# A change to a kernel

A Trainium2 kernel in Tile. Each change is traced through the code before it is run; then its result is given, and at the end why.

## The inputs

From the reference program:

~~~python
D_MODEL = 2048
BATCH = 1
SEQ = 256
DEPTH = 2
N_A = DEPTH // 2
N_B = DEPTH - N_A
EPS = 1e-6
D_FF = 4 * D_MODEL
GLA_HEADS = 4
GLA_DK = (D_MODEL // 2) // GLA_HEADS
GLA_DV = D_MODEL // GLA_HEADS
GLA_GATE_RANK = 16
GLA_GATE_TAU = 16.0
GLA_CHUNK = 64
GLA_QK = GLA_HEADS * GLA_DK
GLA_VV = GLA_HEADS * GLA_DV
GLA_IN = 2 * GLA_QK + 2 * GLA_VV + GLA_GATE_RANK
SWA_HEAD_DIM = 64
SWA_Q_HEADS = D_MODEL // SWA_HEAD_DIM
SWA_KV_HEADS = SWA_Q_HEADS // 8
SWA_GROUP = SWA_Q_HEADS // SWA_KV_HEADS
SWA_WINDOW = 128
SWA_BLOCK = 128
kernel_name = "yoco_gla_swa_sink_hybrid"
_drawn_inputs = setup_inputs
def setup_inputs(seed: int = 0) -> dict:
    key = jax.random.key(seed)
    ks = jax.random.split(key, 20)
    n = jax.random.normal
    f = jnp.float32
    D = D_MODEL
    kvw = SWA_KV_HEADS * SWA_HEAD_DIM
    return {
        "x": n(ks[0], (BATCH, SEQ, D), f),
        "norm_mix": 1.0 + 0.02 * n(ks[1], (DEPTH, D), f),
        "norm_mlp": 1.0 + 0.02 * n(ks[2], (DEPTH, D), f),
        "mlp_w1": n(ks[3], (DEPTH, D, D_FF), f) * D ** -0.5,
        "mlp_w2": n(ks[4], (DEPTH, D_FF, D), f) * D_FF ** -0.5,
        "a_w_in": n(ks[5], (N_A, D, GLA_IN), f) * D ** -0.5,
        "a_w_g2": n(ks[6], (N_A, GLA_GATE_RANK, GLA_QK), f) * GLA_GATE_RANK ** -0.5,
        "a_b_g": 0.1 * n(ks[7], (N_A, GLA_QK), f),
        "a_g_o": 1.0 + 0.02 * n(ks[8], (N_A, GLA_DV), f),
        "a_w_o": n(ks[9], (N_A, GLA_VV, D), f) * GLA_VV ** -0.5,
        "kv_norm": 1.0 + 0.02 * n(ks[10], (D,), f),
        "kv_w_k": n(ks[11], (D, kvw), f) * D ** -0.5,
        "kv_w_v": n(ks[12], (D, kvw), f) * D ** -0.5,
        "kv_g_k": 1.0 + 0.02 * n(ks[13], (SWA_HEAD_DIM,), f),
        "b_w_q": n(ks[14], (N_B, D, SWA_Q_HEADS * SWA_HEAD_DIM), f) * D ** -0.5,
        "b_g_q": 1.0 + 0.02 * n(ks[15], (N_B, SWA_HEAD_DIM), f),
        "b_sinks": 0.5 * n(ks[16], (N_B, SWA_Q_HEADS), f),
        "b_w_o": n(ks[17], (N_B, SWA_Q_HEADS * SWA_HEAD_DIM, D), f) * D ** -0.5,
    }
def setup_inputs(seed=0):
    import zlib
    import numpy as np
    out = dict(_drawn_inputs(seed))
    spreads = {}
    factors = {'a_g_o': 5.132, 'kv_norm': 8.0, 'kv_g_k': 8.0, 'b_g_q': 8.0, 'b_sinks': 34.54}
    for name, (base, spread) in spreads.items():
        noise = np.random.default_rng([zlib.crc32(name.encode()), seed]).standard_normal(out[name].shape)
        drawn = base * np.exp(spread * noise) if base else spread * noise
        out[name] = __import__('jax').numpy.asarray(drawn.astype(out[name].dtype))
    for name, factor in factors.items():
        out[name] = (out[name] * factor).astype(out[name].dtype)
    return out
~~~

## The kernel

This version passes the check below.

~~~python
from contextlib import ExitStack
import concourse.bass as bass
import concourse.tile as tile
from concourse import mybir
from concourse.masks import make_identity
from concourse._compat import with_exitstack
F32 = mybir.dt.float32
F32R = mybir.dt.float32r
I32 = mybir.dt.int32
AF = mybir.ActivationFunctionType
ALU = mybir.AluOpType
AX = mybir.AxisListType
PSUM = bass.MemoryType.PSUM
P = 128
T = 256
NT = T // P
D = 2048
KT = D // P
C = 512
NC4 = D // C
FF = 8192
EPS = 1e-6
H = 4
DK = 256
DV = 512
RANK = 16
TAU = 16.0
GLR0 = 6144
LEVELS = (64, 32, 16, 8, 4, 2, 1)
HD = 64
GRP = 8
NEG = -1.0e30
WS = 3
WHL = 4
WPRI = 60
QPRI = 100
LV = 2
RS = 4
MX = 2
SQ = (2, 2)
ATT = (5, 3), (10, 8), (11, 10)
ATT_LAST = (5, 3), (10, 8), (11, 10)
@with_exitstack
def yoco_kernel(ctx: ExitStack, tc: tile.TileContext, x, norms, mlp_w1, mlp_w2, a_w_in, a_w_g2, a_b_g, a_g_o, a_w_o,
                kv_w_k, kv_w_v, kv_g_k, b_w_q, b_g_q, b_sinks, b_w_o, out):
    nc = tc.nc
    const = ctx.enter_context(tc.tile_pool(name="const", bufs=1))
    xp = ctx.enter_context(tc.tile_pool(name="xp", bufs=NC4 + 1))
    actp = ctx.enter_context(tc.tile_pool(name="actp", bufs=8))
    wp = ctx.enter_context(tc.tile_pool(name="wp", bufs=2))
    sm = ctx.enter_context(tc.tile_pool(name="sm", bufs=2))
    psA = ctx.enter_context(tc.tile_pool(name="psA", bufs=4, space=PSUM))
    psT = ctx.enter_context(tc.tile_pool(name="psT", bufs=2, space=PSUM))
    psM = ctx.enter_context(tc.tile_pool(name="psM", bufs=2, space=PSUM))
    due, now = {}, [0]
    def later(n, fn):
        due.setdefault(now[0] + n, []).append(fn)
    def tick():
        now[0] += 1
        for fn in due.pop(now[0], ()):
            fn()
    def mm(o, l, r, start=True, stop=True, **kw):
        nc.tensor.matmul(o, lhsT=l, rhs=r, start=start, stop=stop, **kw)
    ident = const.tile([P, P], F32, name="ident")
    make_identity(nc, ident)
    identr = const.tile([P, P], F32R, name="identr")
    nc.vector.tensor_copy(out=identr, in_=ident)
    ones = const.tile([P, P], F32, name="ones")
    nc.gpsimd.memset(ones, 1.0)
    gT = const.tile([P, 5 * KT], F32, name="gT")
    with tc.high_priority(offset=WPRI):
        nc.sync.dma_start(out=gT, in_=norms)
    G_MIX0, G_MIX1, G_MLP0, G_MLP1, G_KV = (gT[:, KT * i:KT * (i + 1)] for i in range(5))
    warm = const.tile([P, 1], F32, name="warm")
    nc.scalar.copy(out=warm, in_=ones[:, 0:1])
    mhalf = const.tile([P, 8], F32, name="mhalf")
    nc.gpsimd.memset(mhalf, -0.5)
    def split_w(parts, step=4):
        ws = wp.tile([P, 4, C], F32, name="ws", tag="ws", bufs=WS)
        halves = [(wp.tile([P, 2, C], F32R, name="wh", tag="wh", bufs=WHL),
                   wp.tile([P, 2, C], F32R, name="wl", tag="wl", bufs=WHL)) for _ in range(2)]
        with tc.high_priority(offset=WPRI):
            for k in range(0, 4, step):
                ks = slice(k, k + step)
                o = 0
                for ap in parts:
                    n = ap.shape[1]
                    nc.sync.dma_start(out=ws[:, ks, o:o + n],
                                      in_=ap[k * P:(k + step) * P].rearrange("(k p) n -> p k n", p=P))
                    o += n
            n = min(step, 2)
            for k in range(0, 4, n):
                wh, wl = halves[k // 2]
                js, ks = slice(k % 2, k % 2 + n), slice(k, k + n)
                nc.scalar.copy(out=wh[:, js, :o], in_=ws[:, ks, :o])
                nc.vector.tensor_sub(out=wl[:, js, :o], in0=ws[:, ks, :o], in1=wh.bitcast(F32)[:, js, :o])
        return halves
    def piece(w, col, n=C):
        return lambda kq: [w[kq * C:(kq + 1) * C, col:col + n]]
    def gemm_mov(src, act, evac, step=4):
        accs = []
        def run(kq):
            if kq == 0:
                accs.extend(psA.tile([P, C], F32, name="acc", tag="acc") for _ in range(NT))
            halves = split_w(src(kq), step)
            ah, al = act[kq]
            for k in range(4):
                wh, wl = (w[:, k % 2] for w in halves[k // 2])
                for t in reversed(range(NT)):
                    tt = slice(t * P, (t + 1) * P)
                    st, sp = kq == 0 and k == 0, kq == 3 and k == 3
                    mm(accs[t], ah[:, k, tt], wh, st, False, skip_group_check=True)
                    mm(accs[t], ah[:, k, tt], wl, False, False, skip_group_check=True)
                    mm(accs[t], al[:, k, tt], wh, False, sp, skip_group_check=True)
                if k == 1:
                    tick()
            tick()
            if kq == 3:
                for t in reversed(range(NT)):
                    evac(t, accs[t])
        return run
    def gemm_sta(src, act, evac, widths=(P, P, P, P), step=4):
        nf = len(widths)
        accs = []
        def run(kq):
            if kq == 0:
                accs.extend(psA.tile([P, 2, T], F32, name="acc", tag="acc") for _ in range((nf + 1) // 2))
            halves = split_w(src(kq), step)
            ah, al = act[kq]
            for k in range(4):
                wh, wl = (w[:, k % 2] for w in halves[k // 2])
                for f in range(nf):
                    st, sp = kq == 0 and k == 0 and f % 2 == 0, kq == 3 and k == 3
                    o = accs[f // 2][:widths[f], f % 2, :]
                    fs = slice(f * P, f * P + widths[f])
                    mm(o, wh[:, fs], ah[:, k], st, False, skip_group_check=True)
                    mm(o, wl[:, fs], ah[:, k], False, False, skip_group_check=True)
                    mm(o, wh[:, fs], al[:, k], False, sp, skip_group_check=True)
                if k == 1:
                    tick()
            tick()
            if kq == 3:
                for b, acc in enumerate(accs):
                    evac(b, acc)
        return run
    def go_all(run):
        for kq in range(4):
            run(kq)
    def new_act():
        return (actp.tile([P, 4, T], F32R, name="ah", tag="ah"), actp.tile([P, 4, T], F32R, name="al", tag="al"))
    def scaled(act, kt, src, gcol):
        ah, al = act
        nc.scalar.activation(out=ah[:, kt], in_=src, func=AF.Copy, scale=gcol)
        nc.vector.scalar_tensor_tensor(out=al[:, kt], in0=src, scalar=gcol, in1=ah.bitcast(F32)[:, kt], op0=ALU.mult,
                                       op1=ALU.subtract)
    def rsqrt(o, v, src, mul, n):
        nc.vector.tensor_scalar(out=v, in0=src, scalar1=mul, scalar2=EPS, op0=ALU.mult, op1=ALU.add)
        nc.gpsimd.tensor_tensor(out=o, in0=v, in1=mhalf[:, :n], op=ALU.pow)
    def new_ss():
        return sm.tile([P, 2, T], F32, name="ss", tag="ss")
    def add_ss(ss, xt, first):
        if first:
            nc.gpsimd.tensor_mul(out=ss, in0=xt, in1=xt)
            return
        sq = sm.tile([P, 2, T], F32, name="sq", tag="sq")
        nc.gpsimd.tensor_mul(out=sq, in0=xt, in1=xt)
        nc.gpsimd.tensor_add(out=ss, in0=ss, in1=sq)
    def rstd_of(r, ss):
        ps = psM.tile([P, C], F32, name="rps", tag="ms")
        for t in range(NT):
            mm(ps[:, t:t + 1], ss[:, 0, t * P:(t + 1) * P], ones[:, 0:1])
        v = sm.tile([P, NT], F32, name="rv", tag="rv")
        rsqrt(r, v, ps[:, :NT], 1.0 / D, NT)
    def along(rb, r):
        ps = psM.tile([P, C], F32, name="rps", tag="ms")
        for t in range(NT):
            rw = sm.tile([P, P], F32, name="rw", tag="rw")
            nc.vector.tensor_scalar(out=rw, in0=ones, scalar1=r[:, t:t + 1], scalar2=None, op0=ALU.mult)
            mm(ps[:, t * P:(t + 1) * P], rw, ident)
        nc.scalar.copy(out=rb, in_=ps[:, :T])
    def twice(rb):
        return rb.rearrange("p (o n) -> p o n", o=1).broadcast_to([P, 2, T])
    xt = [xp.tile([P, 4, T], F32, name="xt", tag="xt") for c in range(NC4)]
    act0 = []
    def load_x(c):
        for k in range(0, 4, 2):
            r = c * C + k * P
            with tc.high_priority(offset=0 if (c, k) == (0, 2) else WPRI):
                nc.sync.dma_start(out=xt[c][:, k:k + 2], in_=x[r:r + 2 * P].rearrange("(k p) t -> p k t", p=P))
        act0.append(new_act())
        for kt in range(4):
            scaled(act0[c], kt, xt[c][:, kt], G_MIX0[:, c * 4 + kt:c * 4 + kt + 1])
        if c == 0:
            nc.scalar.activation(out=ssx, in_=xt[c], func=AF.Square)
        else:
            sq = actp.tile([P, 4, T], F32, name="sqx", tag="ah")
            nc.scalar.activation(out=sq, in_=xt[c], func=AF.Square)
            nc.gpsimd.tensor_add(out=ssx, in0=ssx, in1=sq)
    ssx = actp.tile([P, 4, T], F32, name="ssx", tag="al")
    ss = new_ss()
    rstd = sm.tile([P, NT], F32, name="rstd", tag="rstd")
    rb = sm.tile([P, T], F32, name="rb", tag="rb")
    rbq = sm.tile([P, T], F32, name="rbq", tag="rbq", bufs=1)
    rb4, rbq4 = (a.rearrange("p (o t n) -> p o t n", o=1, t=NT).broadcast_to([P, 2, NT, P]) for a in (rb, rbq))
    def rstd_x():
        nc.gpsimd.tensor_add(out=ss, in0=ssx[:, :2], in1=ssx[:, 2:])
        nc.gpsimd.tensor_add(out=ss[:, 0], in0=ss[:, 0], in1=ss[:, 1])
        later(6, lambda: rstd_of(rstd, ss))
        later(8, lambda: along(rb, rstd))
        later(8, lambda: nc.scalar.mul(out=rbq, in_=rb, mul=DK ** -0.5))
    ga = ExitStack()
    gp = ga.enter_context(tc.tile_pool(name="gp", bufs=1))
    g2 = ga.enter_context(tc.tile_pool(name="g2", bufs=2))
    cum = gp.tile([P, NT, P], F32, name="cum")
    nc.gpsimd.memset(cum, 1.0 / TAU)
    for t, sign in enumerate((1, -1)):
        nc.gpsimd.affine_select(out=cum[:, t], in_=cum[:, t], compare_op=ALU.is_ge, fill=0.0, base=0,
                                pattern=[[sign, P]], channel_multiplier=-sign)
    masks = {}
    for s in LEVELS:
        nb = P // (2 * s)
        m = gp.tile([P, NT, nb], F32, name=f"mask{s}")
        nc.gpsimd.memset(m, 1.0)
        for t in range(NT):
            nc.gpsimd.affine_select(out=m[:, t], in_=m[:, t], compare_op=ALU.is_ge, fill=0.0, base=-s * t,
                                    pattern=[[-2 * s, nb]], channel_multiplier=1)
            nc.gpsimd.affine_select(out=m[:, t], in_=m[:, t], compare_op=ALU.is_ge, fill=0.0, base=s * t + s - 1,
                                    pattern=[[2 * s, nb]], channel_multiplier=-1)
        masks[s] = m
    go = gp.tile([P, DV], F32, name="go")
    nc.gpsimd.dma_start(out=go, in_=a_g_o[0].rearrange("(o n) -> o n", o=1).broadcast_to([P, DV]))
    wg2 = gp.tile([P, 1024], F32, name="wg2")
    nc.gpsimd.dma_start(out=wg2[96:112, :], in_=a_w_g2[0])
    nc.gpsimd.dma_start(out=wg2[112:113, :], in_=a_b_g)
    zin = gp.tile([P, T], F32, name="zin")
    nc.gpsimd.memset(zin[96:128, :], 1.0)
    def evac_glr(b, acc):
        nc.vector.tensor_mul(out=zin[96:112, :], in0=acc[96:112, 0, :], in1=rb[96:112, :])
    la = [actp.tile([P, 1024], F32, name="la", tag="ah") for _ in range(NT)]
    bT, qT, kTt = ([actp.tile([P, NT, 4, P], F32, name=n, tag=tag) for _ in range(2)]
                   for n, tag in (("bT", "ah"), ("qT", "al"), ("kTt", "al")))
    AT = gp.tile([P, 3, H, P], F32, name="AT")
    nc.gpsimd.memset(AT, 0.0)
    def gate(t, hh):
        cs = slice(hh * C, (hh + 1) * C)
        zp = psM.tile([P, C], F32, name="zp", tag="ms")
        mm(zp, zin[96:113, t * P:(t + 1) * P], wg2[96:113, cs])
        e = g2.tile([P, C], F32, name="e", tag="og")
        nc.scalar.activation(out=e, in_=zp, func=AF.Abs)
        nc.scalar.activation(out=e, in_=e, func=AF.Exp, scale=-1.0)
        nc.scalar.activation(out=e, in_=e, func=AF.Ln, bias=1.0)
        nc.vector.scalar_tensor_tensor(out=la[t][:, cs], in0=zp, scalar=0.0, in1=e, op0=ALU.min, op1=ALU.subtract)
    def two(a, b):
        return a[:, :, 2 * b:2 * b + 2].rearrange("p t c n -> p c t n")
    def cumsum(c2):
        bp = psM.tile([P, 2, NT, P], F32, name="bp", tag="ms")
        for j in range(2):
            for t in range(NT):
                mm(bp[:, j, t, :], la[t][:, (2 * c2 + j) * P:(2 * c2 + j + 1) * P], cum[:, t])
        nc.scalar.copy(out=two(bT[c2 // 2], c2 % 2), in_=bp)
    def half(a, s, first, width):
        if width:
            o, ot, last = (0, s, [1, s]) if first else (s, -s, [1, s])
        else:
            o, ot, last = s - 1, 1, [0, s]
        return bass.AP(a.tensor, a.offset + o, [list(a.ap[0]), [4 * P + ot, NT], [2 * s, 4 * P // (2 * s)], last])
    def level(s, hp):
        b, q, k = bT[hp], qT[hp], kTt[hp]
        m = g2.tile([P, 2, 4 * P], F32, name="mlev", tag="mlev")
        mk = m[:, 0].rearrange("p (b t n) -> p t b n", t=NT, n=s)
        mq = m[:, 1].rearrange("p (t b n) -> p t b n", t=NT, n=s)
        ref = half(b, s, True, 0)
        nc.vector.tensor_sub(out=mq, in0=half(b, s, False, s), in1=ref)
        if s > 1:
            nc.gpsimd.tensor_sub(out=mk, in0=ref, in1=half(b, s, True, s))
            nc.scalar.activation(out=m, in_=m, func=AF.Exp)
            nc.gpsimd.tensor_mul(out=mk, in0=mk, in1=half(k, s, True, s))
        else:
            nc.scalar.activation(out=m[:, 1], in_=m[:, 1], func=AF.Exp)
            nc.gpsimd.tensor_copy(out=mk, in_=half(k, s, True, s))
        nc.vector.tensor_mul(out=mq, in0=mq, in1=half(q, s, False, s))
        later(LV, lambda: level_gram(s, hp, m))
    def level_gram(s, hp, m):
        nb = P // (2 * s)
        gp_ = psM.tile([P, 2, NT, nb, s], F32, name="gram", tag="ms")
        for h in range(2):
            for d in range(2):
                c = 2 * h + d
                mm(gp_[:, h].rearrange("p t b n -> p (t b n)"), m[:, 0, c * P:(c + 1) * P],
                   m[:, 1].rearrange("p (t c n) -> p t c n", t=NT, c=4)[:, :, c], d == 0, d == 1)
        for t in range(NT):
            dst = AT[:, t, 2 * hp:2 * hp + 2, :].rearrange("p h (b u n) -> p h b u n", u=2, n=s)[:, :, :, 1 - t]
            mk = masks[s][:, t].rearrange("p (o b q) -> p o b q", o=1, q=1).broadcast_to([P, 2, nb, s]).bitcast(I32)
            nc.vector.copy_predicated(out=dst, mask=mk, data=gp_[:, :, t])
    def diag(hp):
        gp_ = psM.tile([P, NT, 2, P], F32, name="gram", tag="ms")
        for t in range(NT):
            for h in range(2):
                for d in range(2):
                    mm(gp_[:, t, h], kTt[hp][:, t, 2 * h + d], qT[hp][:, t, 2 * h + d], d == 0, d == 1)
        mk = ident.rearrange("p (o n) -> p o n", o=1).broadcast_to([P, 2, P]).bitcast(I32)
        for t in range(NT):
            nc.vector.copy_predicated(out=AT[:, t, 2 * hp:2 * hp + 2], mask=mk, data=gp_[:, t])
    def cross(hp):
        b, q, k = bT[hp], qT[hp], kTt[hp]
        m = g2.tile([P, NT, 4, P], F32, name="mlev", tag="mlev")
        ref = b[:, 0, :, P - 1:P].broadcast_to([P, 4, P])
        nc.vector.tensor_sub(out=m[:, 0], in0=ref, in1=b[:, 0])
        nc.scalar.activation(out=m[:, 0], in_=m[:, 0], func=AF.Exp)
        nc.scalar.activation(out=m[:, 1], in_=b[:, 1], func=AF.Exp)
        nc.gpsimd.tensor_mul(out=m[:, 0], in0=m[:, 0], in1=k[:, 0])
        nc.vector.tensor_mul(out=m[:, 1], in0=m[:, 1], in1=q[:, 1])
        def gram():
            gp_ = psM.tile([P, 2, P], F32, name="gram", tag="ms")
            for h in range(2):
                for d in range(2):
                    mm(gp_[:, h], m[:, 0, 2 * h + d], m[:, 1, 2 * h + d], d == 0, d == 1)
            nc.scalar.copy(out=AT[:, 2, 2 * hp:2 * hp + 2], in_=gp_)
        later(LV, gram)
    w_in = a_w_in[0]
    def gemm_k(c, step=4):
        def evac_k(b, acc):
            def scale():
                nc.vector.tensor_mul(out=two(kTt[c], b), in0=acc.rearrange("p c (t n) -> p c t n", t=NT), in1=rb4)
            later(8 if c == 0 else 1, scale)
        return gemm_sta(piece(w_in, 1024 + c * C), act0, evac_k, step=step)
    def gemm_q(c):
        def evac_q(b, acc):
            nc.vector.tensor_mul(out=two(qT[c], b), in0=acc.rearrange("p c (t n) -> p c t n", t=NT), in1=rbq4)
        return gemm_sta(piece(w_in, c * C), act0, evac_q)
    def levels(hp):
        later(2, lambda: diag(hp))
        for i, s in enumerate(LEVELS):
            later(1 + 2 * i, lambda s=s: level(s, hp))
        later(1 + 2 * len(LEVELS), lambda: cross(hp))
    run = gemm_k(0, step=1)
    for c in range(NC4):
        load_x(c)
        if c == NC4 - 1:
            rstd_x()
        run(c)
    go_all(gemm_sta(piece(w_in, GLR0 - 96, 112), act0, evac_glr, widths=(112,)))
    for hh in range(2):
        for t in range(NT):
            later(1 + 2 * hh + t, lambda t=t, hh=hh: gate(t, hh))
    for c2 in range(4):
        later(7 + c2 + c2 // 2, lambda c2=c2: cumsum(c2))
    go_all(gemm_q(0))
    levels(0)
    go_all(gemm_k(1))
    go_all(gemm_q(1))
    levels(1)
    vs, gs = {}, {}
    def mix(h, t, act):
        op = psM.tile([P, DV], F32, name="op", tag="ms")
        if t == 0:
            mm(op, AT[:, 0, h], vs[h, 0])
        else:
            mm(op, AT[:, 2, h], vs[h, 0], True, False)
            mm(op, AT[:, 1, h], vs[h, 1], False, True)
        junk = sm.tile([P, C], F32, name="junk", tag="junk", bufs=1)
        ov = sm.tile([P, 2], F32, name="ov", tag="ov")
        nc.scalar.activation(out=junk, in_=op, func=AF.Square, accum_out=ov[:, 0:1])
        rsqrt(ov[:, 1:2], ov[:, 0:1], ov[:, 0:1], 1.0 / DV, 1)
        og = g2.tile([P, DV], F32, name="og", tag="og")
        nc.vector.scalar_tensor_tensor(out=og, in0=op, scalar=ov[:, 1:2], in1=gs[h, t], op0=ALU.mult, op1=ALU.mult)
        oh = g2.tile([P, DV], F32R, name="oh", tag="oh")
        ol = g2.tile([P, DV], F32R, name="ol", tag="ol")
        nc.scalar.copy(out=oh, in_=og)
        nc.gpsimd.tensor_sub(out=ol, in0=og, in1=oh.bitcast(F32))
        def flip():
            tt = slice(t * P, (t + 1) * P)
            for src, dst in ((oh, act[0]), (ol, act[1])):
                tp = psT.tile([P, 4, P], F32R, name="tp", tag="tp")
                for k in range(4):
                    nc.tensor.transpose(out=tp[:, k, :], in_=src[:, k * P:(k + 1) * P], identity=identr)
                nc.scalar.copy(out=dst[:, :, tt], in_=tp.bitcast(F32))
        later(MX, flip)
    acto = [None] * H
    def mix_head(h, t):
        if t == 0:
            acto[h] = new_act()
        mix(h, t, acto[h])
    for h in range(H):
        def evac_v(t, acc, h=h):
            v = g2.tile([P, DV], F32, name="v", tag="v", bufs=4)
            nc.scalar.activation(out=v, in_=acc, func=AF.Copy, scale=rstd[:, t:t + 1])
            vs[h, t] = v
        def evac_r(t, acc, h=h):
            g = g2.tile([P, DV], F32, name="g", tag="g", bufs=4)
            nc.scalar.activation(out=g, in_=acc, func=AF.Silu, scale=rstd[:, t:t + 1])
            nc.gpsimd.tensor_mul(out=g, in0=g, in1=go)
            gs[h, t] = g
        go_all(gemm_mov(piece(w_in, 2048 + h * C), act0, evac_v))
        go_all(gemm_mov(piece(w_in, 4096 + h * C), act0, evac_r))
        for t in range(NT):
            later(2 + t, lambda h=h, t=t: mix_head(h, t))
    def finish(ss, acts, gains, c, b):
        add_ss(ss, xt[c][:, 2 * b:2 * b + 2], c == 0 and b == 0)
        if c == NC4 - 1 and b == 1:
            nc.gpsimd.tensor_add(out=ss[:, 0], in0=ss[:, 0], in1=ss[:, 1])
        for a, g in zip(acts, gains):
            if b == 0:
                a.append(new_act())
            for kt in range(2 * b, 2 * b + 2):
                scaled(a[c], kt, xt[c][:, kt], g[:, c * 4 + kt:c * 4 + kt + 1])
    def residual(w, act, gains):
        ss = new_ss()
        acts = [[] for _ in gains]
        def gemm(c):
            def evac(b, acc):
                xs = xt[c][:, 2 * b:2 * b + 2]
                nc.vector.tensor_add(out=xs, in0=acc, in1=xs)
                finish(ss, acts, gains, c, b)
            return gemm_sta(piece(w, c * C), act, evac)
        runs = [gemm(c) for c in range(NC4)]
        for c, kq in ((0, 0), (0, 1), (1, 0), (1, 1), (0, 2), (1, 2)):
            runs[c](kq)
        assert not due
        for c, kq in ((0, 3), (1, 3)):
            runs[c](kq)
        for c in (2, 3):
            go_all(runs[c])
        return acts, ss
    (actm,), ss = residual(a_w_o[0], acto, (G_MLP0,))
    ga.close()
    def mlp(w1, w2, act, ss, gains):
        mx = ExitStack()
        mp = mx.enter_context(tc.tile_pool(name="mp", bufs=2))
        r = sm.tile([P, NT], F32, name="rstd", tag="rstd")
        rb = sm.tile([P, T], F32, name="rb", tag="rb")
        later(RS, lambda: rstd_of(r, ss))
        later(RS + 2, lambda: along(rb, r))
        rb2 = twice(rb)
        nss = new_ss() if gains else None
        acts = [[] for _ in gains]
        xold = {}
        for g in range(4):
            us = []
            for c in range(NC4):
                u = new_act()
                us.append(u)
                def evac_u(b, acc, u=u):
                    ah, al = u
                    bs = slice(2 * b, 2 * b + 2)
                    m = mp.tile([P, 2, T], F32, name="m", tag="m")
                    m2 = mp.tile([P, 2, T], F32, name="m2", tag="m2")
                    nc.scalar.activation(out=m, in_=acc, func=AF.Relu)
                    nc.gpsimd.tensor_mul(out=m, in0=m, in1=rb2)
                    nc.scalar.activation(out=ah[:, bs], in_=m, func=AF.Square)
                    nc.gpsimd.tensor_mul(out=m2, in0=m, in1=m)
                    nc.vector.tensor_sub(out=al[:, bs], in0=m2, in1=ah.bitcast(F32)[:, bs])
                go_all(gemm_sta(piece(w1, g * D + c * C), act, evac_u))
            for c in range(NC4):
                if gains:
                    def evac_x(b, acc, c=c):
                        xs = xt[c][:, 2 * b:2 * b + 2]
                        if g < 3:
                            nc.vector.tensor_add(out=xs, in0=acc, in1=xs)
                            return
                        if b == 0:
                            xold[c], xt[c] = xt[c], xp.tile([P, 4, T], F32, name="xt", tag="xt")
                        xo, xs = (a[c][:, 2 * b:2 * b + 2] for a in (xold, xt))
                        nc.vector.tensor_add(out=xs[:, :, :P], in0=acc[:, :, :P], in1=xo[:, :, :P])
                        nc.vector.tensor_add(out=xs[:, :, T - 1:P - 1:-1], in0=acc[:, :, P:], in1=xo[:, :, P:])
                        finish(nss, acts, gains, c, b)
                else:
                    def evac_x(b, acc, c=c):
                        xs = xt[c][:, 2 * b:2 * b + 2]
                        nc.vector.tensor_add(out=xs, in0=acc, in1=xs)
                        if g == 3:
                            r = c * C + 2 * b * P
                            nc.sync.dma_start(out=out[r:r + 2 * P].rearrange("(k p) t -> p k t", p=P), in_=xs)
                go_all(gemm_sta(piece(w2[g * D:(g + 1) * D], c * C), us, evac_x))
        mx.close()
        return acts, nss
    (actk, actq), ss = mlp(mlp_w1[0], mlp_w2[0], actm, ss, (G_KV, G_MIX1))
    rstd = sm.tile([P, NT], F32, name="rstd", tag="rstd")
    later(RS, lambda: rstd_of(rstd, ss))
    sa = ExitStack()
    sp = sa.enter_context(tc.tile_pool(name="sp", bufs=1))
    s2 = sa.enter_context(tc.tile_pool(name="s2", bufs=2))
    own = sp.tile([P, P], F32, name="own")
    nc.gpsimd.memset(own, 1.0)
    nc.gpsimd.affine_select(out=own, in_=own, compare_op=ALU.is_ge, fill=0.0, base=0, pattern=[[-1, P]],
                            channel_multiplier=1)
    bias0 = sp.tile([P, P], F32, name="bias0")
    nc.gpsimd.memset(bias0, 0.0)
    nc.gpsimd.affine_select(out=bias0, in_=bias0, compare_op=ALU.is_ge, fill=NEG, base=0, pattern=[[-1, P]],
                            channel_multiplier=1)
    ownT = sp.tile([P, P], F32, name="ownT")
    nc.gpsimd.memset(ownT, 1.0)
    nc.gpsimd.affine_select(out=ownT, in_=ownT, compare_op=ALU.is_ge, fill=0.0, base=0, pattern=[[1, P]],
                            channel_multiplier=-1)
    prevT = sp.tile([P, P], F32, name="prevT")
    nc.gpsimd.tensor_sub(out=prevT, in0=ones, in1=ownT)
    nsink = sp.tile([P, 32], F32, name="nsink")
    nc.gpsimd.dma_start(out=nsink, in_=b_sinks.broadcast_to([P, 32]))
    nc.gpsimd.tensor_scalar(out=nsink, in0=nsink, scalar1=-1.0, scalar2=None, op0=ALU.mult)
    gk = sp.tile([P, 2, HD], F32, name="gk")
    nc.gpsimd.dma_start(out=gk[:, 0], in_=kv_g_k.rearrange("(o n) -> o n", o=1).broadcast_to([P, HD]))
    nc.gpsimd.dma_start(out=gk[:, 1], in_=b_g_q.broadcast_to([P, HD]))
    gkq = sp.tile([P, 1, HD], F32, name="gkq")
    nc.vector.scalar_tensor_tensor(out=gkq[:, 0], in0=gk[:, 0], scalar=HD ** -0.5, in1=gk[:, 1], op0=ALU.mult,
                                   op1=ALU.mult)
    def rows(m, n):
        return m.rearrange("p (o n) -> p o n", o=1).broadcast_to([P, n, P])
    kh = sp.tile([P, 4, NT, P], F32R, name="kh")
    kl = sp.tile([P, 4, NT, P], F32R, name="kl")
    vv = sp.tile([P, NT, 4, HD], F32, name="vv")
    def head_norm(acc, n, t):
        sq = s2.tile([P, n, HD], F32, name="hsq", tag="hsq", bufs=1)
        nc.scalar.activation(out=sq, in_=acc, func=AF.Square, scale=rstd[:, t:t + 1])
        hv = s2.tile([P, 2, 8], F32, name="hv", tag="hv")
        nc.vector.tensor_reduce(out=hv[:, 0, :n], in_=sq, axis=AX.X, op=ALU.add)
        rsqrt(hv[:, 1, :n], hv[:, 0, :n], hv[:, 0, :n], 1.0 / HD, n)
        return hv[:, 1, :n]
    def flip(src, n, dst):
        for i in range(0, n, 4):
            tp = psT.tile([P, 4, P], F32R, name="tp", tag="tp")
            for j in range(4):
                nc.tensor.transpose(out=tp[:, j, :], in_=src(i + j), identity=identr)
            nc.scalar.copy(out=dst(i), in_=tp.bitcast(F32))
    def evac_kv(t, acc):
        a = acc.rearrange("p (h d) -> p h d", d=HD)
        rq = head_norm(a[:, 0:4], 4, t)
        rq = rq.rearrange("p (n o) -> p n o", o=1).broadcast_to([P, 4, HD])
        kn = s2.tile([P, 4, 1, HD], F32, name="kn", tag="kn")
        nc.vector.scalar_tensor_tensor(out=kn[:, :, 0], in0=a[:, 0:4], scalar=rstd[:, t:t + 1], in1=rq, op0=ALU.mult,
                                       op1=ALU.mult)
        nc.scalar.activation(out=vv[:, t], in_=a[:, 4:8], func=AF.Copy, scale=rstd[:, t:t + 1])
        nc.vector.tensor_mul(out=kn[:, :, 0], in0=kn[:, :, 0], in1=gkq.broadcast_to([P, 4, HD]))
        khl = s2.tile([P, 2, 4, 2, HD], F32R, name="khl", tag="qhl")
        kn2 = kn.broadcast_to([P, 4, 2, HD])
        nc.scalar.copy(out=khl[:, 0], in_=kn2)
        nc.vector.tensor_sub(out=khl[:, 1], in0=kn2, in1=khl.bitcast(F32)[:, 0])
        later(2 + t, lambda: flip(lambda i: khl[:, i // 4, i % 4].rearrange("p a d -> p (a d)"), 8,
                                  lambda i: (kh, kl)[i // 4][:, :, t]))
    go_all(gemm_mov(lambda kq: [kv_w_k[kq * C:(kq + 1) * C, :], kv_w_v[kq * C:(kq + 1) * C, :]], actk, evac_kv))
    acta = [None] * 4
    qTs = {}
    def evac_q2(g):
        def evac(t, acc):
            a = acc.rearrange("p (h d) -> p h d", d=HD)
            qhl = s2.tile([P, 8, 2, HD], F32R, name="qhl", tag="qhl")
            with tc.high_priority(offset=QPRI):
                nc.scalar.copy(out=qhl[:, :, 0], in_=a)
                nc.vector.tensor_sub(out=qhl[:, :, 1], in0=a, in1=qhl.bitcast(F32)[:, :, 0])
            f = s2.tile([P, 8], F32, name="f", tag="f")
            nc.gpsimd.tensor_mul(out=f, in0=head_norm(a, 8, t), in1=rstd[:, t:t + 1].broadcast_to([P, 8]))
            q = s2.tile([P, 8, P], F32R, name="qTt", tag="qTt")
            later(SQ[t], lambda: flip(lambda i: qhl[:, i].rearrange("p a d -> p (a d)"), 8, lambda i: q[:, i:i + 4]))
            qTs[g, t] = q, f
        return evac
    def scores(g, t, sc):
        q = qTs[g, t][0]
        n = 4 if t == 0 else 2
        for i in range(0, 8, n):
            ps = psM.tile([P, n, t + 1, P], F32, name="sps", tag="ms")
            for j in range(n):
                o = ps[:, j].rearrange("p w n -> p (w n)")
                for kk, (st, sp_) in ((kh, (True, False)), (kl, (False, True))):
                    mm(o, q[:, i + j], kk[:, g, :t + 1].rearrange("p w n -> p (w n)"), st, sp_)
            d = sc[:, i:i + n]
            if t == 0:
                nc.vector.tensor_add(out=d, in0=ps[:, :, 0], in1=rows(bias0, n))
            else:
                nc.scalar.copy(out=d, in_=ps[:, :, 0])
                nc.vector.copy_predicated(out=d, mask=rows(own, n).bitcast(I32), data=ps[:, :, 1])
    def softmax(g, t, sc):
        f = qTs[g, t][1]
        st = s2.tile([P, 4, 8], F32, name="st", tag="st")
        nmx, es, su, rd = (st[:, i] for i in range(4))
        nc.vector.tensor_reduce(out=nmx, in_=sc, axis=AX.X, op=ALU.max)
        nc.vector.tensor_mul(out=nmx, in0=nmx, in1=f)
        nc.vector.scalar_tensor_tensor(out=nmx, in0=nmx, scalar=-1.0, in1=nsink[:, 8 * g:8 * g + 8], op0=ALU.mult,
                                       op1=ALU.min)
        nc.gpsimd.tensor_sub(out=es, in0=nmx, in1=nsink[:, 8 * g:8 * g + 8])
        for h in range(8):
            nc.scalar.activation(out=sc[:, h], in_=sc[:, h], func=AF.Exp, bias=nmx[:, h:h + 1], scale=f[:, h:h + 1],
                                 accum_out=su[:, h:h + 1])
        nc.scalar.activation(out=es, in_=es, func=AF.Exp)
        nc.vector.tensor_add(out=rd, in0=su, in1=es)
        nc.vector.reciprocal(out=rd, in_=rd)
        nc.gpsimd.tensor_mul(out=sc, in0=sc, in1=st[:, 3].rearrange("p (b o) -> p b o", o=1).broadcast_to([P, 8, P]))
    def masked(t, sc):
        scp = sc.rearrange("p (a f) n -> p f a n", f=2)
        pos = []
        for f in range(2):
            tp = psT.tile([P, 4, P], F32, name="tp", tag="tp")
            for p in range(4):
                nc.tensor.transpose(out=tp[:, p, :], in_=scp[:, f, p], identity=ident)
            po = s2.tile([P, 4, P], F32, name="po", tag="po")
            if t == 0:
                nc.scalar.copy(out=po, in_=tp)
                pos.append(((po, 0),))
            else:
                pv = s2.tile([P, 4, P], F32, name="pv", tag="pv")
                for o, m in ((po, ownT), (pv, prevT)):
                    nc.vector.tensor_mul(out=o, in0=tp, in1=rows(m, 4))
                pos.append(((po, 1), (pv, 0)))
        return pos
    def weighted(g, t, pos):
        if acta[g] is None:
            acta[g] = new_act()
        ah, al = acta[g]
        ops = psM.tile([P, 4, P], F32, name="ops", tag="ms")
        for f in range(2):
            for i, (p, w) in enumerate(pos[f]):
                mm(ops[f * HD:(f + 1) * HD], vv[:, w, g], p, i == 0, i == t)
        tt = slice(t * P, (t + 1) * P)
        nc.scalar.copy(out=ah[:, :, tt], in_=ops)
        nc.vector.tensor_sub(out=al[:, :, tt], in0=ops, in1=ah.bitcast(F32)[:, :, tt])
    def attend(g):
        sc, pos = {}, {}
        def a(t):
            sc[t] = s2.tile([P, 8, P], F32, name="sc", tag="sc")
            scores(g, t, sc[t])
            softmax(g, t, sc[t])
        def b(t):
            pos[t] = masked(t, sc[t])
        for t in range(NT):
            sa_, sb_, sc_ = (x[t] for x in (ATT if g < 3 else ATT_LAST))
            later(sa_, lambda t=t: a(t))
            later(sb_, lambda t=t: b(t))
            later(sc_, lambda t=t: weighted(g, t, pos[t]))
    for g in range(4):
        go_all(gemm_mov(piece(b_w_q[0], g * C), actq, evac_q2(g)))
        attend(g)
    (actm,), ss = residual(b_w_o[0], acta, (G_MLP1,))
    sa.close()
    mlp(mlp_w1[1], mlp_w2[1], actm, ss, ())
_INS = ["x", "norms", "mlp_w1", "mlp_w2", "a_w_in", "a_w_g2", "a_b_g", "a_g_o", "a_w_o", "kv_w_k", "kv_w_v", "kv_g_k",
        "b_w_q", "b_g_q", "b_sinks", "b_w_o"]
_OUTS = [((D, T), "float32")]
def _layout(inputs):
    import numpy as _np
    r = {k: _np.asarray(v) for k, v in inputs.items()}
    x = r["x"][0]
    r["x"] = _np.concatenate([x[:P], x[:P - 1:-1]]).T
    norms = _np.concatenate([r["norm_mix"], r["norm_mlp"], r["kv_norm"][None]])
    r["norms"] = norms.reshape(5 * KT, P).T
    return {n: _np.ascontiguousarray(r[n]) for n in _INS}
def kernel(**inputs):
    import numpy as _np
    import concourse.bacc as _bacc
    import concourse.tile as _tile
    from concourse import mybir as _mybir
    from concourse.bass_utils import run_bass_kernel_spmd as _run
    nc = _bacc.Bacc("TRN2", target_bir_lowering=False, num_devices=1)
    arrays, args = {}, []
    for name, a in _layout(inputs).items():
        arrays[f"in_{name}_dram"] = a
        args.append(nc.dram_tensor(f"in_{name}_dram", a.shape, _mybir.dt.from_np(a.dtype), kind="ExternalInput").ap())
    for i, (shape, dtype) in enumerate(_OUTS):
        dt = _mybir.dt.from_np(_np.dtype(dtype))
        args.append(nc.dram_tensor(f"out_{i}_dram", shape, dt, kind="ExternalOutput").ap())
    with _tile.TileContext(nc) as tc:
        yoco_kernel(tc, *args)
    r = _run(nc, [arrays], core_ids=[0])
    return _np.ascontiguousarray(r.results[0]["out_0_dram"].T)[None]
~~~

## The check

Each version is built for the chip and then run in the instruction-level simulator with its race detector on. The run must end, and the outputs must be finite and agree with the reference within bounds. A version can fail by a data race, a semaphore race, a deadlock, NaN or inf, wrong values, a read of memory that it has not written, or a refusal by the build. The simulator fills memory that was never written with NaN and refuses most reads of bytes that still belong to an earlier tile. Tile gives a tile its slot at its first write; tiles of one tag take their slots in the order in which the code first writes them, while other ready work may be reordered; a deadlock over slots is found when the kernel is built.

## Change 1, to the kernel above

~~~diff
--- before.py
+++ after.py
@@ -49,9 +49,18 @@
     actp = ctx.enter_context(tc.tile_pool(name="actp", bufs=8))
     wp = ctx.enter_context(tc.tile_pool(name="wp", bufs=2))
     sm = ctx.enter_context(tc.tile_pool(name="sm", bufs=2))
-    psA = ctx.enter_context(tc.tile_pool(name="psA", bufs=4, space=PSUM))
-    psT = ctx.enter_context(tc.tile_pool(name="psT", bufs=2, space=PSUM))
-    psM = ctx.enter_context(tc.tile_pool(name="psM", bufs=2, space=PSUM))
+    ps = {}
+    def mixer_banks(stack):
+        ps.clear()
+        for name, n in (("tp", 2), ("ms", 2), ("acc", 4)):
+            ps[name] = stack.enter_context(tc.tile_pool(name=f"ps_{name}", bufs=n, space=PSUM))
+    def mlp_banks(stack):
+        ps.clear()
+        ps["wide"] = stack.enter_context(tc.tile_pool(name="ps_wide", bufs=4, space=PSUM))
+    def bank(shape, tag, dtype=F32):
+        return ps[tag].tile(shape, dtype, name=tag, tag=tag)
+    def small():
+        return bank([P, C], "ms") if "ms" in ps else bank([P, 2, C], "wide")[:, 0]
     due, now = {}, [0]
     def later(n, fn):
         due.setdefault(now[0] + n, []).append(fn)
@@ -101,9 +110,9 @@
         accs = []
         def run(kq):
             if kq == 0:
-                accs.extend(psA.tile([P, C], F32, name="acc", tag="acc") for _ in range(NT))
+                accs.extend(bank([P, C], "acc") for _ in range(NT))
             halves = split_w(src(kq), step)
-            ah, al = act[kq]
+            ah, al, _ = act[kq]
             for k in range(4):
                 wh, wl = (w[:, k % 2] for w in halves[k // 2])
                 for t in reversed(range(NT)):
@@ -124,9 +133,9 @@
         accs = []
         def run(kq):
             if kq == 0:
-                accs.extend(psA.tile([P, 2, T], F32, name="acc", tag="acc") for _ in range((nf + 1) // 2))
+                accs.extend(bank([P, 2, T], "acc") for _ in range((nf + 1) // 2))
             halves = split_w(src(kq), step)
-            ah, al = act[kq]
+            ah, al, _ = act[kq]
             for k in range(4):
                 wh, wl = (w[:, k % 2] for w in halves[k // 2])
                 for f in range(nf):
@@ -143,13 +152,36 @@
                 for b, acc in enumerate(accs):
                     evac(b, acc)
         return run
+    def gemm_wide(src, act, evac):
+        accs = []
+        def run(kq):
+            if kq == 0:
+                accs.extend(bank([P, 2, 2, T], "wide") for _ in range(2))
+            halves = split_w(src(kq))
+            ah, _, a = act[kq]
+            for k in range(4):
+                wh, wl = (w[:, k % 2] for w in halves[k // 2])
+                for f in range(4):
+                    o = accs[f // 2][:, f % 2]
+                    fs = slice(f * P, (f + 1) * P)
+                    mm(o.rearrange("p u t -> p (u t)"), wh[:, fs], a[:, k].rearrange("p u t -> p (u t)"),
+                       kq == 0 and k == 0, False, skip_group_check=True)
+                    mm(o[:, 1], wl[:, fs], ah[:, k], False, kq == 3 and k == 3, skip_group_check=True)
+                if k == 1:
+                    tick()
+            tick()
+            if kq == 3:
+                for b, acc in enumerate(accs):
+                    evac(b, acc)
+        return run
     def go_all(run):
         for kq in range(4):
             run(kq)
     def new_act():
-        return (actp.tile([P, 4, T], F32R, name="ah", tag="ah"), actp.tile([P, 4, T], F32R, name="al", tag="al"))
+        a = actp.tile([P, 4, 2, T], F32R, name="act", tag="act")
+        return a[:, :, 0], a[:, :, 1], a
     def scaled(act, kt, src, gcol):
-        ah, al = act
+        ah, al, _ = act
         nc.scalar.activation(out=ah[:, kt], in_=src, func=AF.Copy, scale=gcol)
         nc.vector.scalar_tensor_tensor(out=al[:, kt], in0=src, scalar=gcol, in1=ah.bitcast(F32)[:, kt], op0=ALU.mult,
                                        op1=ALU.subtract)
@@ -166,18 +198,18 @@
         nc.gpsimd.tensor_mul(out=sq, in0=xt, in1=xt)
         nc.gpsimd.tensor_add(out=ss, in0=ss, in1=sq)
     def rstd_of(r, ss):
-        ps = psM.tile([P, C], F32, name="rps", tag="ms")
-        for t in range(NT):
-            mm(ps[:, t:t + 1], ss[:, 0, t * P:(t + 1) * P], ones[:, 0:1])
+        pt = small()
+        for t in range(NT):
+            mm(pt[:, t:t + 1], ss[:, 0, t * P:(t + 1) * P], ones[:, 0:1])
         v = sm.tile([P, NT], F32, name="rv", tag="rv")
-        rsqrt(r, v, ps[:, :NT], 1.0 / D, NT)
+        rsqrt(r, v, pt[:, :NT], 1.0 / D, NT)
     def along(rb, r):
-        ps = psM.tile([P, C], F32, name="rps", tag="ms")
+        pt = small()
         for t in range(NT):
             rw = sm.tile([P, P], F32, name="rw", tag="rw")
             nc.vector.tensor_scalar(out=rw, in0=ones, scalar1=r[:, t:t + 1], scalar2=None, op0=ALU.mult)
-            mm(ps[:, t * P:(t + 1) * P], rw, ident)
-        nc.scalar.copy(out=rb, in_=ps[:, :T])
+            mm(pt[:, t * P:(t + 1) * P], rw, ident)
+        nc.scalar.copy(out=rb, in_=pt[:, :T])
     def twice(rb):
         return rb.rearrange("p (o n) -> p o n", o=1).broadcast_to([P, 2, T])
     xt = [xp.tile([P, 4, T], F32, name="xt", tag="xt") for c in range(NC4)]
@@ -193,11 +225,13 @@
         if c == 0:
             nc.scalar.activation(out=ssx, in_=xt[c], func=AF.Square)
         else:
-            sq = actp.tile([P, 4, T], F32, name="sqx", tag="ah")
+            sq = actp.tile([P, 4, T], F32, name="sqx", tag="act")
             nc.scalar.activation(out=sq, in_=xt[c], func=AF.Square)
             nc.gpsimd.tensor_add(out=ssx, in0=ssx, in1=sq)
-    ssx = actp.tile([P, 4, T], F32, name="ssx", tag="al")
+    ssx = actp.tile([P, 4, T], F32, name="ssx", tag="act")
     ss = new_ss()
+    pa = ExitStack()
+    mixer_banks(pa)
     rstd = sm.tile([P, NT], F32, name="rstd", tag="rstd")
     rb = sm.tile([P, T], F32, name="rb", tag="rb")
     rbq = sm.tile([P, T], F32, name="rbq", tag="rbq", bufs=1)
@@ -236,14 +270,14 @@
     nc.gpsimd.memset(zin[96:128, :], 1.0)
     def evac_glr(b, acc):
         nc.vector.tensor_mul(out=zin[96:112, :], in0=acc[96:112, 0, :], in1=rb[96:112, :])
-    la = [actp.tile([P, 1024], F32, name="la", tag="ah") for _ in range(NT)]
-    bT, qT, kTt = ([actp.tile([P, NT, 4, P], F32, name=n, tag=tag) for _ in range(2)]
-                   for n, tag in (("bT", "ah"), ("qT", "al"), ("kTt", "al")))
+    la = actp.tile([P, NT, 1024], F32, name="la", tag="act")
+    bT, qT, kTt = (actp.tile([P, 2, NT, 4, P], F32, name=n, tag="act") for n in ("bT", "qT", "kTt"))
+    la, bT, qT, kTt = ([a[:, i] for i in range(2)] for a in (la, bT, qT, kTt))
     AT = gp.tile([P, 3, H, P], F32, name="AT")
     nc.gpsimd.memset(AT, 0.0)
     def gate(t, hh):
         cs = slice(hh * C, (hh + 1) * C)
-        zp = psM.tile([P, C], F32, name="zp", tag="ms")
+        zp = bank([P, C], "ms")
         mm(zp, zin[96:113, t * P:(t + 1) * P], wg2[96:113, cs])
         e = g2.tile([P, C], F32, name="e", tag="og")
         nc.scalar.activation(out=e, in_=zp, func=AF.Abs)
@@ -253,7 +287,7 @@
     def two(a, b):
         return a[:, :, 2 * b:2 * b + 2].rearrange("p t c n -> p c t n")
     def cumsum(c2):
-        bp = psM.tile([P, 2, NT, P], F32, name="bp", tag="ms")
+        bp = bank([P, 2, NT, P], "ms")
         for j in range(2):
             for t in range(NT):
                 mm(bp[:, j, t, :], la[t][:, (2 * c2 + j) * P:(2 * c2 + j + 1) * P], cum[:, t])
@@ -282,7 +316,7 @@
         later(LV, lambda: level_gram(s, hp, m))
     def level_gram(s, hp, m):
         nb = P // (2 * s)
-        gp_ = psM.tile([P, 2, NT, nb, s], F32, name="gram", tag="ms")
+        gp_ = bank([P, 2, NT, nb, s], "ms")
         for h in range(2):
             for d in range(2):
                 c = 2 * h + d
@@ -293,7 +327,7 @@
             mk = masks[s][:, t].rearrange("p (o b q) -> p o b q", o=1, q=1).broadcast_to([P, 2, nb, s]).bitcast(I32)
             nc.vector.copy_predicated(out=dst, mask=mk, data=gp_[:, :, t])
     def diag(hp):
-        gp_ = psM.tile([P, NT, 2, P], F32, name="gram", tag="ms")
+        gp_ = bank([P, NT, 2, P], "ms")
         for t in range(NT):
             for h in range(2):
                 for d in range(2):
@@ -311,7 +345,7 @@
         nc.gpsimd.tensor_mul(out=m[:, 0], in0=m[:, 0], in1=k[:, 0])
         nc.vector.tensor_mul(out=m[:, 1], in0=m[:, 1], in1=q[:, 1])
         def gram():
-            gp_ = psM.tile([P, 2, P], F32, name="gram", tag="ms")
+            gp_ = bank([P, 2, P], "ms")
             for h in range(2):
                 for d in range(2):
                     mm(gp_[:, h], m[:, 0, 2 * h + d], m[:, 1, 2 * h + d], d == 0, d == 1)
@@ -352,7 +386,7 @@
     levels(1)
     vs, gs = {}, {}
     def mix(h, t, act):
-        op = psM.tile([P, DV], F32, name="op", tag="ms")
+        op = bank([P, DV], "ms")
         if t == 0:
             mm(op, AT[:, 0, h], vs[h, 0])
         else:
@@ -371,7 +405,7 @@
         def flip():
             tt = slice(t * P, (t + 1) * P)
             for src, dst in ((oh, act[0]), (ol, act[1])):
-                tp = psT.tile([P, 4, P], F32R, name="tp", tag="tp")
+                tp = bank([P, 4, P], "tp", F32R)
                 for k in range(4):
                     nc.tensor.transpose(out=tp[:, k, :], in_=src[:, k * P:(k + 1) * P], identity=identr)
                 nc.scalar.copy(out=dst[:, :, tt], in_=tp.bitcast(F32))
@@ -424,8 +458,10 @@
         return acts, ss
     (actm,), ss = residual(a_w_o[0], acto, (G_MLP0,))
     ga.close()
+    pa.close()
     def mlp(w1, w2, act, ss, gains):
         mx = ExitStack()
+        mlp_banks(mx)
         mp = mx.enter_context(tc.tile_pool(name="mp", bufs=2))
         r = sm.tile([P, NT], F32, name="rstd", tag="rstd")
         rb = sm.tile([P, T], F32, name="rb", tag="rb")
@@ -441,43 +477,41 @@
                 u = new_act()
                 us.append(u)
                 def evac_u(b, acc, u=u):
-                    ah, al = u
+                    ah, al, _ = u
                     bs = slice(2 * b, 2 * b + 2)
                     m = mp.tile([P, 2, T], F32, name="m", tag="m")
                     m2 = mp.tile([P, 2, T], F32, name="m2", tag="m2")
-                    nc.scalar.activation(out=m, in_=acc, func=AF.Relu)
+                    nc.scalar.copy(out=m, in_=acc[:, :, 1])
+                    nc.vector.tensor_add(out=m, in0=acc[:, :, 0], in1=m)
                     nc.gpsimd.tensor_mul(out=m, in0=m, in1=rb2)
-                    nc.scalar.activation(out=ah[:, bs], in_=m, func=AF.Square)
-                    nc.gpsimd.tensor_mul(out=m2, in0=m, in1=m)
-                    nc.vector.tensor_sub(out=al[:, bs], in0=m2, in1=ah.bitcast(F32)[:, bs])
-                go_all(gemm_sta(piece(w1, g * D + c * C), act, evac_u))
+                    nc.vector.scalar_tensor_tensor(out=m2, in0=m, scalar=0.0, in1=m, op0=ALU.max, op1=ALU.mult)
+                    nc.scalar.copy(out=ah[:, bs], in_=m2)
+                    nc.gpsimd.tensor_sub(out=al[:, bs], in0=m2, in1=ah.bitcast(F32)[:, bs])
+                go_all(gemm_wide(piece(w1, g * D + c * C), act, evac_u))
             for c in range(NC4):
-                if gains:
-                    def evac_x(b, acc, c=c):
-                        xs = xt[c][:, 2 * b:2 * b + 2]
-                        if g < 3:
-                            nc.vector.tensor_add(out=xs, in0=acc, in1=xs)
-                            return
-                        if b == 0:
-                            xold[c], xt[c] = xt[c], xp.tile([P, 4, T], F32, name="xt", tag="xt")
-                        xo, xs = (a[c][:, 2 * b:2 * b + 2] for a in (xold, xt))
-                        nc.vector.tensor_add(out=xs[:, :, :P], in0=acc[:, :, :P], in1=xo[:, :, :P])
-                        nc.vector.tensor_add(out=xs[:, :, T - 1:P - 1:-1], in0=acc[:, :, P:], in1=xo[:, :, P:])
-                        finish(nss, acts, gains, c, b)
-                else:
-                    def evac_x(b, acc, c=c):
-                        xs = xt[c][:, 2 * b:2 * b + 2]
-                        nc.vector.tensor_add(out=xs, in0=acc, in1=xs)
+                def evac_x(b, acc, c=c):
+                    xs = xt[c][:, 2 * b:2 * b + 2]
+                    nc.vector.tensor_add(out=xs, in0=acc[:, :, 1], in1=xs)
+                    if g < 3 or not gains:
+                        nc.vector.tensor_add(out=xs, in0=acc[:, :, 0], in1=xs)
                         if g == 3:
                             r = c * C + 2 * b * P
                             nc.sync.dma_start(out=out[r:r + 2 * P].rearrange("(k p) t -> p k t", p=P), in_=xs)
-                go_all(gemm_sta(piece(w2[g * D:(g + 1) * D], c * C), us, evac_x))
+                        return
+                    if b == 0:
+                        xold[c], xt[c] = xt[c], xp.tile([P, 4, T], F32, name="xt", tag="xt")
+                    xo, xs = (a[c][:, 2 * b:2 * b + 2] for a in (xold, xt))
+                    nc.vector.tensor_add(out=xs[:, :, :P], in0=acc[:, :, 0, :P], in1=xo[:, :, :P])
+                    nc.vector.tensor_add(out=xs[:, :, T - 1:P - 1:-1], in0=acc[:, :, 0, P:], in1=xo[:, :, P:])
+                    finish(nss, acts, gains, c, b)
+                go_all(gemm_wide(piece(w2[g * D:(g + 1) * D], c * C), us, evac_x))
         mx.close()
         return acts, nss
     (actk, actq), ss = mlp(mlp_w1[0], mlp_w2[0], actm, ss, (G_KV, G_MIX1))
     rstd = sm.tile([P, NT], F32, name="rstd", tag="rstd")
     later(RS, lambda: rstd_of(rstd, ss))
     sa = ExitStack()
+    mixer_banks(sa)
     sp = sa.enter_context(tc.tile_pool(name="sp", bufs=1))
     s2 = sa.enter_context(tc.tile_pool(name="s2", bufs=2))
     own = sp.tile([P, P], F32, name="own")
@@ -517,7 +551,7 @@
         return hv[:, 1, :n]
     def flip(src, n, dst):
         for i in range(0, n, 4):
-            tp = psT.tile([P, 4, P], F32R, name="tp", tag="tp")
+            tp = bank([P, 4, P], "tp", F32R)
             for j in range(4):
                 nc.tensor.transpose(out=tp[:, j, :], in_=src(i + j), identity=identr)
             nc.scalar.copy(out=dst(i), in_=tp.bitcast(F32))
@@ -556,17 +590,17 @@
         q = qTs[g, t][0]
         n = 4 if t == 0 else 2
         for i in range(0, 8, n):
-            ps = psM.tile([P, n, t + 1, P], F32, name="sps", tag="ms")
+            pt = bank([P, n, t + 1, P], "ms")
             for j in range(n):
-                o = ps[:, j].rearrange("p w n -> p (w n)")
+                o = pt[:, j].rearrange("p w n -> p (w n)")
                 for kk, (st, sp_) in ((kh, (True, False)), (kl, (False, True))):
                     mm(o, q[:, i + j], kk[:, g, :t + 1].rearrange("p w n -> p (w n)"), st, sp_)
             d = sc[:, i:i + n]
             if t == 0:
-                nc.vector.tensor_add(out=d, in0=ps[:, :, 0], in1=rows(bias0, n))
+                nc.vector.tensor_add(out=d, in0=pt[:, :, 0], in1=rows(bias0, n))
             else:
-                nc.scalar.copy(out=d, in_=ps[:, :, 0])
-                nc.vector.copy_predicated(out=d, mask=rows(own, n).bitcast(I32), data=ps[:, :, 1])
+                nc.scalar.copy(out=d, in_=pt[:, :, 0])
+                nc.vector.copy_predicated(out=d, mask=rows(own, n).bitcast(I32), data=pt[:, :, 1])
     def softmax(g, t, sc):
         f = qTs[g, t][1]
         st = s2.tile([P, 4, 8], F32, name="st", tag="st")
@@ -587,7 +621,7 @@
         scp = sc.rearrange("p (a f) n -> p f a n", f=2)
         pos = []
         for f in range(2):
-            tp = psT.tile([P, 4, P], F32, name="tp", tag="tp")
+            tp = bank([P, 4, P], "tp")
             for p in range(4):
                 nc.tensor.transpose(out=tp[:, p, :], in_=scp[:, f, p], identity=ident)
             po = s2.tile([P, 4, P], F32, name="po", tag="po")
@@ -603,8 +637,8 @@
     def weighted(g, t, pos):
         if acta[g] is None:
             acta[g] = new_act()
-        ah, al = acta[g]
-        ops = psM.tile([P, 4, P], F32, name="ops", tag="ms")
+        ah, al, _ = acta[g]
+        ops = bank([P, 4, P], "ms")
         for f in range(2):
             for i, (p, w) in enumerate(pos[f]):
                 mm(ops[f * HD:(f + 1) * HD], vv[:, w, g], p, i == 0, i == t)
~~~

### Trace

1. The diff, hunk by hunk.
- PSUM pools: `psA`/`psT`/`psM` become a dict `ps`. `mixer_banks` holds tp 2, ms 2, acc 4; `mlp_banks` holds wide 4. `bank` and `small` pick a tile at call time.
- `gemm_mov`, `gemm_sta`: tiles come from `bank`, and activations become 3-tuples.
- `gemm_wide`: new, with accumulators `[P,2,2,T]` and 512-column matmuls over ah|al.
- `new_act`: one tile `[P,4,2,T]`, tag `act`, replaces tags `ah` and `al`.
- `rstd_of`, `along`: use `small()`.
- `load_x`, `ssx`: tag `act`; `mixer_banks(pa)` is opened there.
- `la`, `bT`, `qT`, `kTt`: one `act` slot each, split by index.
- `gate`, `cumsum`, `level_gram`, `diag`, `cross`, `mix`: `ms` and `tp` by `bank`.
- `pa.close()` before the MLP; `mlp_banks(mx)` inside it.
- `evac_u`: sums two PSUM halves, then computes relu squared.
- `evac_x`: the two variants merge, and the lo half is added first.
- `mixer_banks(sa)`; attention uses `bank`.

2. PSUM space. The mixer set has `tp` 2 × 1 bank, `ms` 2 × 1 and `acc` 4 × 1, which is 8 banks. `[P, 2, 2, T]` fp32 is 2·2·256·4 = 4096 B, two banks, and four slots make 8 banks. The two sets never coexist if closing is right: `ga.close()` then `pa.close()` is last-in-first-out, `mx.close()` precedes `mixer_banks(sa)`, and `sa.close()` precedes the second `mlp`. Is a deferred function left that names a closed pool? `assert not due` in `residual` closes that for both entries to `mlp`. Inside `mlp`, `later(RS…)` is tick 4 and `RS+2` is tick 6, both inside the first `gemm_wide` (8 ticks), when `ps` holds `wide`. `small()` then takes `[P,2,C]`, one wide slot, and returns its first bank. Closes.

3. Wide slots in the first gemm: two accumulators are held, `rstd_of` takes the third and `along` the fourth; both are consumed without needing anything later. Gemm c=1 takes its two after those reads. `evac_u` reads `rb2`, which `along` wrote at tick 6, before the evacuation after tick 8. No cycle.

4. `gemm_wide` arithmetic. `o = accs[f // 2][:, f % 2]` is `[P,2,T]`, 2048 B, exactly one bank. The first matmul writes 512 columns: `wh·ah` into u=0 and `wh·al` into u=1. The second adds `wl·ah` into u=1. `start` is set only at kq=0, k=0 and only on the full-bank matmul; each f has its own bank, so no start clears another group's written bits. The u=0 half never receives a stop flag. The Trainium skill's PSUM page says `last_mm` has no observable effect on hardware, and `skip_group_check=True` is given. `a[:, k]` is contiguous, 512 elements, so its rearrange is legal. The sum of the halves is the old three-product result.

5. `act` slots. Each is 4·2·256·4 = 8192 B; eight make 65536 B, the same as 8·4096 for `ah` plus 8·4096 for `al`. In loading: act0[0], ssx, act0[1], sqx, act0[2], sqx, act0[3], sqx is 8 at most. After `rstd_x` four remain. `kTt` is first written at tick 16 (evacuation at tick 8, plus 8), then `la`, `bT`, `qT`: 4+4 = 8. `la` is `[P,2,1024]`, 8192 B, and the other three are each 2·2·4·128·4 = 8192 B.

6. The next `act` request is acto[0], written in `flip`, about 20 ticks after `levels(1)`. Its slot comes from `la`, last read by `cumsum`. Could acto[1..3] wait on `bT`, `qT`, `kTt` forever? Their last uses come in `cross(1)` at tick 15 after `levels(1)`; acto[1] comes some 16 ticks after acto[0]. These are freed by work already in the code before them. In `residual`, actm takes the four act0 slots. In the MLP, actm 4 plus us 4 is 8. At g=3, actk/actq for c=0 and 1 take actm's four; c=2 waits for `us`, whose last reader is gemm c=3, and that has its own two wide slots beside c=2's two. No wait closes on itself.

7. The views. `half` uses `a.tensor`, `a.offset + o` and `a.ap[0]`; with `a = bT[hp]` now a slice, the offset carries the hp part, and later steps stay within the 1024 elements of that slice. `scaled` uses `ah[:, kt]`, 256 contiguous elements. Every unpack found takes three values, and `mix` uses `act[0]`, `act[1]`. Closes.

8. `evac_u`. ScalarE copies `acc[:, :, 1]` to SBUF, and VectorE adds `acc[:, :, 0]` with `m`: one PSUM tensor input, which the Trainium skill's PSUM page requires. GpSimd touches only `m`, `m2`, `rb2`, `ah`, `al`, all SBUF. `max(m,0)*m` is relu squared, and `rb` is positive. Correct.

9. `evac_x`, g = 0, 1, 2. `xs = xt[c][:, 2 * b:2 * b + 2]`, add lo, then `if g < 3 or not gains` add hi, return. Both operands are written, and the order is kept by the dependency on `xs`. For the second MLP, `gains` is `()`, so g=3 adds both and stores by DMA. Right.

10. `evac_x`, first MLP, g=3, c=0, b=0. `xs` names old `xt[0][:, 0:2]`, and lo is added. Then `xold[c], xt[c] = xt[c], xp.tile(...)`. `xo` is the old tile's 0:2, `xs` the new tile's 0:2; the hi sums are written, the second half of tokens reversed. The new tile takes its slot here: `xp` has `NC4 + 1` = 5 and four are held, so it is the fifth slot.

11. Same c=0, b=1. Which tile does the opening `xs` name? `xt[0]` was rebound at b=0, so `xs` is the new tile's `[:, 2:4]`. Then `nc.vector.tensor_add(out=xs, in0=acc[:, :, 1], in1=xs)` reads it. Who wrote those bytes? At b=0 only `[:, 0:2]` of the new tile was written, by the two adds into `xs` and nothing else. `finish(…, 0, 0)` reads `xt[c][:, 0:2]` only. The writers of 2:4 are the two adds below, after this read. In the code before the change the early `xs` at g=3 was never used before being rebound, so this read is new.

12. What it holds. For c=0 the fifth `xp` slot has had no earlier tile, so bytes 2048–4095 per partition are the simulator's never-written fill. For c=1 the new tile takes the slot of an older `xt`, so its 2:4 half still belongs to that earlier tile, a read the simulator refuses. Both occur on every schedule, because the instruction's operand is fixed at trace time.

13. Consequence if it were let through: the lo sum goes into the new tile and is then overwritten by `acc[:, :, 0]` + `xo`, while `xo` = `xold[0][:, 2:4]` never receives lo. Rows 2:4 of each block would lack the low-order products, a small error. It is met only after the read itself.

14. The remaining places: `scores`, `masked`, `weighted` keep shapes and tags; `bank([P, 4, P], "tp")` is 2048 B for both dtypes. `ops` is read by copy and subtract as before. Nothing further.

15. Weighing. The one certain fault is the read in step 11, at g=3, c=0, b=1 of the first MLP: a half tile that no instruction has written, followed at c=1 by a half still holding an earlier tile's bytes. A NaN sum from the c=0 read is another face of the same access, and the lost low half comes behind it. The forecast is a failure by an unwritten read.

Verdict before the run: it reads memory that it has not written, or goes out of bounds (chance of passing: 3 in 100).

### Result

The version read memory that it had not written, or went out of bounds.

~~~text
RuntimeError: Attempt to read data for sbuf tensor xt_9214 (id: 1145) accessed memory that's uninitialized
~~~

## Trying a fix

Step 11 names this fault: at `g == 3`, `c == 0`, `b == 1`, the opening `xs` already names the rebound `xt[0]`. The message's uninitialized SBUF tensor `xt_9214` (id 1145) is likely that new tile; its half `[:, 2:4]` has no writer before the low-half `tensor_add`.

~~~diff
--- before.py
+++ after.py
@@ -491,5 +491,5 @@
             for c in range(NC4):
                 def evac_x(b, acc, c=c):
-                    xs = xt[c][:, 2 * b:2 * b + 2]
+                    xs = xold.get(c, xt[c])[:, 2 * b:2 * b + 2]
                     nc.vector.tensor_add(out=xs, in0=acc[:, :, 1], in1=xs)
                     if g < 3 or not gains:
~~~

At `b == 1`, `xold` holds `c`, so the low half is added into the old tile that `xo` then reads; the new half is only written. At `b == 0`, for `g < 3` and in the second `mlp`, `xold` has no entry and `xt[c]` stays. The old tile was already read at `b == 1`, so five `xp` slots still suffice. Attention and the second `mlp` may not have run yet, so a hidden second fault remains the main risk. Chance of passing: 91 in 100.

The patched version passed the check.

The run confirms the cure in the simulator; the patched version was not run on a chip. The low sum now enters the old tile that `xo` reads, so the lost low products of step 13 are mended by the same line. The edit gives up no part of the change: the merged `evac_x`, `gemm_wide` and the wide banks stay. The printed code shows no other place with this slip.

## Why change 1 failed

The deciding rule comes from the check: a byte that nothing has written may not be read by a `tensor_add`. The old kernel had the same early `xs`, but at g = 3 it rebound the name before any instruction used it.

On a chip (not run) the stale bytes would be overwritten by `acc[:, :, 0]` plus `xo`. However, `xo` would lack `acc[:, :, 1]`, so half of each block would silently lose the `wh·al` and `wl·ah` products of g = 3. The code settles that loss; its size is not known.

The trace in hindsight. The forecast was right, by the real cause. Step 11 decided it: it asked which tile the opening `xs` names at b = 1 and who had written it. Step 12 placed the c = 0 case in a slot with no earlier tile, which agrees with "uninitialized". Recounted: 4 wide slots of 4096 B are 8 banks; 8 `act` slots of 8192 B are 65536 B; `kTt` is first written at tick 16.

The patched version keeps the pools, the `act` slots and `gemm_wide` unchanged, so its pass settles the doubts of steps 2 to 6 for the simulator.

To carry over. When an accumulation is hoisted above a rebinding of its target in a callback that is called more than once, evaluate the target name on the call after the rebinding, and ask who wrote that part of the new tile.
